# Reordering of the seven-product feed-forward stage: slot order of gate and up columns, operand combination passes, scratch tile choice and reload start

A Trainium2 kernel in Tile, reviewed for correctness before it was run.

## The reference

~~~python
import jax, jax.numpy as jnp
from jax import lax
import numpy as np
D_MODEL = 1024
BATCH = 1
SEQ = 1024
DEPTH = 1
D_MIX = D_MODEL
GDN_HEADS = 4
GDN_HEAD_DIM = 128
GDN_WIDTH = GDN_HEADS * GDN_HEAD_DIM
POOL_WINDOWS = (2, 4, 8, 16)
POOL_GROUPS = len(POOL_WINDOWS)
POOL_WIDTH = D_MIX - GDN_WIDTH
POOL_GROUP_DIM = POOL_WIDTH // POOL_GROUPS
CONV_K = 4
CHUNK = 64
D_FF = ((8 * D_MODEL // 3 + 255) // 256) * 256
D_IN = 4 * GDN_WIDTH + 2 * GDN_HEADS + POOL_WIDTH
N_MOD = 9
EPS = 1e-6
kernel_name = "hybrid_gdn_pool_macaron_adaln"
def rms_norm(x, gain):
    xf = x.astype(jnp.float32)
    y = xf * lax.rsqrt(jnp.mean(xf * xf, axis=-1, keepdims=True) + EPS)
    return (y * gain.astype(jnp.float32)).astype(x.dtype)
def l2_normalize(x):
    xf = x.astype(jnp.float32)
    return xf * lax.rsqrt(jnp.sum(xf * xf, axis=-1, keepdims=True) + EPS)
def modulate(h, shift, scale):
    return h * (1 + scale[:, None, :]) + shift[:, None, :]
def swiglu(h, w_gate, w_up, w_down):
    return (jax.nn.silu(h @ w_gate) * (h @ w_up)) @ w_down
def causal_depthwise_conv_silu(x, w):
    C = x.shape[-1]
    y = lax.conv_general_dilated(
        x, w[:, None, :].astype(x.dtype), window_strides=(1,), padding=[(CONV_K - 1, 0)],
        dimension_numbers=("NWC", "WIO", "NWC"), feature_group_count=C)
    return jax.nn.silu(y)
def gated_delta_rule_chunked(q, k, v, g, beta):
    B, T, H, Dk = q.shape
    Dv = v.shape[-1]
    N = T // CHUNK
    def chunks(t):
        t = t.reshape((B, N, CHUNK, H) + t.shape[3:])
        return jnp.moveaxis(t, 3, 1)
    q, k, v, g, beta = chunks(q), chunks(k), chunks(v), chunks(g), chunks(beta)
    g_cum = jnp.cumsum(g, axis=-1)
    causal = jnp.tril(jnp.ones((CHUNK, CHUNK), dtype=bool))
    strict = jnp.tril(jnp.ones((CHUNK, CHUNK), dtype=bool), -1)
    diff = g_cum[..., :, None] - g_cum[..., None, :]
    decay = jnp.where(causal, jnp.exp(jnp.where(causal, diff, 0.0)), 0.0)
    k_beta = k * beta[..., None]
    m = jnp.where(strict, jnp.einsum("bhnid,bhnjd->bhnij", k_beta, k) * decay, 0.0)
    a = m + jnp.eye(CHUNK, dtype=m.dtype)
    u = lax.linalg.triangular_solve(a, v * beta[..., None], left_side=True, lower=True)
    w = lax.linalg.triangular_solve(a, k_beta * jnp.exp(g_cum)[..., None], left_side=True, lower=True)
    intra = jnp.einsum("bhnid,bhnjd->bhnij", q, k) * decay
    g_last = g_cum[..., -1:]
    q_dec = q * jnp.exp(g_cum)[..., None]
    k_dec = k * jnp.exp(g_last - g_cum)[..., None]
    chunk_decay = jnp.exp(g_last[..., 0])
    xs = tuple(jnp.moveaxis(t, 2, 0) for t in (q_dec, k_dec, u, w, intra, chunk_decay))
    def step(S, inp):
        qd, kd, un, wn, an, cd = inp
        v_new = un - jnp.einsum("bhck,bhkv->bhcv", wn, S)
        o = jnp.einsum("bhck,bhkv->bhcv", qd, S) + jnp.einsum("bhij,bhjv->bhiv", an, v_new)
        S = S * cd[..., None, None] + jnp.einsum("bhck,bhcv->bhkv", kd, v_new)
        return S, o
    S0 = jnp.zeros((B, H, Dk, Dv), jnp.float32)
    _, o = lax.scan(step, S0, xs)
    return jnp.transpose(o, (1, 0, 3, 2, 4)).reshape(B, T, H, Dv)
def multiscale_causal_pool(p):
    B, T, _ = p.shape
    pf = p.astype(jnp.float32).reshape(B, T, POOL_GROUPS, POOL_GROUP_DIM)
    cs0 = jnp.concatenate([jnp.zeros_like(pf[:, :1]), jnp.cumsum(pf, axis=1)], axis=1)
    t1 = jnp.arange(1, T + 1, dtype=jnp.float32)
    outs = []
    for gi, win in enumerate(POOL_WINDOWS):
        cur = cs0[:, 1:, gi]
        lag = jnp.concatenate(
            [jnp.zeros((B, win - 1, POOL_GROUP_DIM), jnp.float32), cs0[:, :T - win + 1, gi]], axis=1)
        cnt = jnp.minimum(t1, win)[None, :, None]
        outs.append((cur - lag) / cnt - pf[:, :, gi])
    return jnp.stack(outs, axis=2)
def setup_inputs(seed: int = 0) -> dict:
    key = jax.random.key(seed)
    ks = jax.random.split(key, 24)
    f32 = jnp.float32
    L, D = DEPTH, D_MODEL
    def nrm(k, shape, scale):
        return jax.random.normal(k, shape, f32) * scale
    def gain(k, shape):
        return 1.0 + 0.02 * jax.random.normal(k, shape, f32)
    dt = jnp.exp(jax.random.uniform(ks[11], (L, GDN_HEADS), f32, np.log(1e-3), np.log(1e-1)))
    return {
        "x": nrm(ks[0], (BATCH, SEQ, D), 1.0),
        "c": nrm(ks[1], (BATCH, D), 1.0),
        "w_ada": nrm(ks[2], (L, D, N_MOD * D), 0.5 * D ** -0.5),
        "b_ada": nrm(ks[3], (L, N_MOD * D), 0.01),
        "norm_ffn1": gain(ks[4], (L, D)),
        "ffn1_gate": nrm(ks[5], (L, D, D_FF), D ** -0.5),
        "ffn1_up": nrm(ks[6], (L, D, D_FF), D ** -0.5),
        "ffn1_down": nrm(ks[7], (L, D_FF, D), D_FF ** -0.5),
        "norm_mix": gain(ks[8], (L, D)),
        "w_in": nrm(ks[9], (L, D, D_IN), D ** -0.5),
        "conv_w": nrm(ks[10], (L, CONV_K, 3 * GDN_WIDTH), CONV_K ** -0.5),
        "a_log": jnp.log(jax.random.uniform(ks[12], (L, GDN_HEADS), f32, 1.0, 16.0)),
        "dt_bias": dt + jnp.log(-jnp.expm1(-dt)),
        "gdn_norm": gain(ks[13], (L, GDN_HEAD_DIM)),
        "pool_w": nrm(ks[14], (L, POOL_GROUPS, POOL_GROUP_DIM, POOL_GROUP_DIM), POOL_GROUP_DIM ** -0.5),
        "pool_scale": gain(ks[15], (L, POOL_WIDTH)),
        "w_out": nrm(ks[16], (L, D_MIX, D), D_MIX ** -0.5),
        "norm_ffn2": gain(ks[17], (L, D)),
        "ffn2_gate": nrm(ks[18], (L, D, D_FF), D ** -0.5),
        "ffn2_up": nrm(ks[19], (L, D, D_FF), D ** -0.5),
        "ffn2_down": nrm(ks[20], (L, D_FF, D), D_FF ** -0.5),
        "final_norm": gain(ks[21], (D,)),
    }
def reference(x, c, w_ada, b_ada, norm_ffn1, ffn1_gate, ffn1_up, ffn1_down, norm_mix, w_in, conv_w,
              a_log, dt_bias, gdn_norm, pool_w, pool_scale, w_out, norm_ffn2, ffn2_gate, ffn2_up,
              ffn2_down, final_norm):
    B, T, _ = x.shape
    H, Dh, GW = GDN_HEADS, GDN_HEAD_DIM, GDN_WIDTH
    split_at = [3 * GW, 4 * GW, 4 * GW + H, 4 * GW + 2 * H]
    for l in range(DEPTH):
        mod = (jax.nn.silu(c) @ w_ada[l] + b_ada[l]).reshape(B, N_MOD, D_MODEL)
        h = modulate(rms_norm(x, norm_ffn1[l]), mod[:, 0], mod[:, 1])
        x = x + 0.5 * mod[:, 2][:, None, :] * swiglu(h, ffn1_gate[l], ffn1_up[l], ffn1_down[l])
        h = modulate(rms_norm(x, norm_mix[l]), mod[:, 3], mod[:, 4])
        proj = h @ w_in[l]
        qkv, z, b_raw, a_raw, p = jnp.split(proj, split_at, axis=-1)
        qkv = causal_depthwise_conv_silu(qkv, conv_w[l])
        q, k, v = jnp.split(qkv, 3, axis=-1)
        q = l2_normalize(q.reshape(B, T, H, Dh)) * (Dh ** -0.5)
        k = l2_normalize(k.reshape(B, T, H, Dh))
        v = v.reshape(B, T, H, Dh).astype(jnp.float32)
        beta = jax.nn.sigmoid(b_raw.astype(jnp.float32))
        g = -jnp.exp(a_log[l].astype(jnp.float32)) * jax.nn.softplus(
            a_raw.astype(jnp.float32) + dt_bias[l].astype(jnp.float32))
        o = gated_delta_rule_chunked(q, k, v, g, beta)
        o = rms_norm(o, gdn_norm[l]) * jax.nn.silu(z.reshape(B, T, H, Dh).astype(jnp.float32))
        gdn_out = o.reshape(B, T, GW).astype(x.dtype)
        pooled = multiscale_causal_pool(p)
        pooled = jnp.einsum("btgi,gio->btgo", pooled, pool_w[l].astype(jnp.float32))
        pool_out = (pooled.reshape(B, T, POOL_WIDTH) * pool_scale[l].astype(jnp.float32)).astype(x.dtype)
        mixed = jnp.concatenate([gdn_out, pool_out], axis=-1) @ w_out[l]
        x = x + mod[:, 5][:, None, :] * mixed
        h = modulate(rms_norm(x, norm_ffn2[l]), mod[:, 6], mod[:, 7])
        x = x + 0.5 * mod[:, 8][:, None, :] * swiglu(h, ffn2_gate[l], ffn2_up[l], ffn2_down[l])
    return rms_norm(x, final_norm)
_drawn_inputs = setup_inputs
def setup_inputs(seed=0):
    import zlib
    import numpy as np
    out = dict(_drawn_inputs(seed))
    spreads = {}
    factors = {'b_ada': 5.518,
     'norm_ffn1': 8.0,
     'norm_mix': 8.0,
     'a_log': 2.745,
     'gdn_norm': 38.744,
     'pool_scale': 28.714,
     'norm_ffn2': 40.699,
     'final_norm': 7.84}
    for name, (base, spread) in spreads.items():
        noise = np.random.default_rng([zlib.crc32(name.encode()), seed]).standard_normal(out[name].shape)
        drawn = base * np.exp(spread * noise) if base else spread * noise
        out[name] = __import__('jax').numpy.asarray(drawn.astype(out[name].dtype))
    for name, factor in factors.items():
        out[name] = (out[name] * factor).astype(out[name].dtype)
    return out
~~~

## The kernel before

This version passed the check below.

Parts that the change does not touch are left out, as marked.

~~~python
from contextlib import ExitStack
import concourse.bass as bass
import concourse.tile as tile
from concourse import mybir
from concourse._compat import with_exitstack
from concourse.masks import make_identity
F32 = mybir.dt.float32
F32R = mybir.dt.float32r
AF = mybir.ActivationFunctionType
ALU = mybir.AluOpType
AX = mybir.AxisListType
P = 128
D = 1024
T = 1024
HT = 512
KT = D // P
DFF = 2816
NH = 4
NBH = 4
EPS = 1e-6
NPAIR = DFF // (2 * P)
NS = NPAIR - 1
SLOTS = ("p1", "p2", "p5", "p6", "p3", "p7", "q4")
WINDOWS = (2, 4, 8, 16)
class Order:
    HOP = 0.2
    SAME = 0.13
    TABLE = 1.3
    def __init__(self, **free):
        self.left = dict(free)
        self.flags, self.tasks, self.events = set(), [], []
# ... lines 32 to 59 left out
    def run(self):
# ... lines 61 to 63 left out
        while self.tasks:
# ... lines 65 to 71 left out
            for task in self.tasks:
# ... lines 73 to 77 left out
                elif a[0] == "flag":
                    if a[1] not in self.flags:
                        continue
                    key = (task["ready"], task["rank"], task["seq"], task)
                elif a[0] == "wait":
                    key = (task["ready"], task["rank"], task["seq"], task)
                else:
# ... lines 85 to 100 left out
            if a[0] == "need":
                self.left[a[1]] -= a[2]
                self.step(task, at, at)
            elif a[0] in ("flag", "wait"):
                self.step(task, at, at)
            else:
# ... lines 107 to 119 left out
):
# ... lines 121 to 131 left out
    V, S, G, PE = Pin(nc.vector, "V"), Pin(nc.scalar, "S"), Pin(nc.gpsimd, "G"), Pin(nc.tensor, "PE")
# ... lines 133 to 136 left out
    const = ctx.enter_context(tc.tile_pool(name="const", bufs=1))
    apool = ctx.enter_context(tc.tile_pool(name="apool", bufs=1))
    hpool = ctx.enter_context(tc.tile_pool(name="hpool", bufs=1))
    gpool = ctx.enter_context(tc.tile_pool(name="gpool", bufs=1))
    rawp = ctx.enter_context(tc.tile_pool(name="rawp", bufs=4))
    splitp = ctx.enter_context(tc.tile_pool(name="splitp", bufs=6))
    work = ctx.enter_context(tc.tile_pool(name="work", bufs=2))
    small = ctx.enter_context(tc.tile_pool(name="small", bufs=4))
    psum = ctx.enter_context(tc.tile_pool(name="psum", bufs=2, space=bass.MemoryType.PSUM))
    dram = ctx.enter_context(tc.tile_pool(name="dram", bufs=1, space=bass.MemoryType.DRAM))
    def bank(tag="mm"):
        bufs = {"mm": 2, "aux": 3, "rec": 1, "po": 2}[tag]
        return psum.tile([P, HT], F32, tag=tag, bufs=bufs, name=nm(tag))
    def pm():
        return work.tile([P, HT], F32, tag="pm", bufs=4, name=nm("pm"))
    def cvt(n=HT):
        return work.tile([P, n], F32, tag="cv", bufs=4, padded_shape=[P, 528], name=nm("cv"))
    def gtile(i, dt=F32):
        return gpool.tile([P, HT], dt, tag=f"G{i}", name=nm(f"G{i}"))
    def atile(i, dt=F32):
        return apool.tile([P, HT], dt, tag=f"A{i}", name=nm(f"A{i}"))
    def htile(k, h):
        return hpool.tile([P, 2, HT], F32R, tag=f"H{k}_{h}", name=nm(f"H{k}_{h}"))
    def cst(shape, name):
        return const.tile(shape, F32, tag=name, name=name)
# ... lines 162 to 165 left out
    mgt = const.tile([P, P], F32R, tag="mgt", name="mgt")
# ... lines 167 to 169 left out
    LEVELS = [16, 32, 64]
# ... lines 171 to 193 left out
    A = {}
    def load_x(h):
        if h == 0:
            for n in range(4):
                t = hpool.tile([P, D], F32, tag=f"H{n}_1", name=nm("x"))
# ... lines 199 to 224 left out
    def rms_x(ss):
        rx = small.tile([P, 4], F32, tag="rx", bufs=2, name=nm("rx"))
# ... lines 227 to 232 left out
    def spread_x(diag):
        ps = bank("aux")
        PE.matmul(ps, lhsT=ones, rhs=diag, start=True, stop=True)
        R = work.tile([P, HT], F32, tag="U", bufs=4, name=nm("R"))
# ... lines 237 to 251 left out
    class Quarter:
        def __init__(self, q):
            self.q, self.tiles, self.acc = q, [], None
            for k in range(KT):
                if q == 0:
                    t = apool.tile([P, 2, 256], F32, tag=f"A{8 + k}", name=nm("adah"))
                elif k % 2 == 0:
                    pair = hpool.tile([P, 2, 2, 256], F32, tag=f"H{4 + k // 2}_{q % 2}", name=nm("adah"))
# ... lines 260 to 264 left out
        def multiply(self, E, ks):
            for k in ks:
# ... lines 267 to 269 left out
                elif E is V:
                    self.acc = work.tile([P, 2, 256], F32, tag="U", bufs=4, name=nm("ada"))
                    V.tensor_scalar(self.acc, raw, col, None, op0=ALU.mult)
                elif self.acc:
                    t = cvt().rearrange("p (j m) -> p j m", j=2)
                    S.mul(t, raw, col)
                    G.tensor_tensor(self.acc, self.acc, t, op=ALU.add)
                else:
                    self.acc = work.tile([P, 2, 256], F32, tag="U", bufs=4, name=nm("ada"))
# ... lines 279 to 294 left out
        def reduce(self, ps):
            self.red = small.tile([P, 4], F32, tag="red", name=nm("red"))
# ... lines 297 to 307 left out
    def unit_load(src):
        raw = rawp.tile([P, 4, P], F32, tag="raw", name=nm("raw"))
        nc.sync.dma_start(out=raw[:, : src.shape[1]], in_=src)
        return raw
    def unit_high(raw, n=4):
        ws = splitp.tile([P, 2, 4, P], F32R, tag="split", name=nm("split"))
# ... lines 314 to 326 left out
    def first_units(cols3):
        return [lambda w=w, j=j, u=u: wunit(w.rearrange("a (k p) f -> p (a k) f", p=P)[:, 4 * u : 4 * u + 4, j * P : (j + 1) * P]) for u in range(2) for w, j in cols3]
    def wcol(w, j, off=0):
        return [wunit(src) for src in wsrc(w, j, off)]
# ... lines 331 to 334 left out
    def three(ps, ws, j, mv, first, last):
        for e, (a, b) in enumerate(((0, 0), (0, 1), (1, 0))):
            yield ("PE", 0.2153)
            PE.matmul(ps, lhsT=ws[:, a, j], rhs=mv[b], start=first and e == 0, stop=last and e == 2)
# ... lines 339 to 341 left out
    H, XN = {}, {}
    def ad():
        return work.tile([P, HT], F32, tag="ad", bufs=6, name=nm("ad"))
    def ztile(dt=F32):
        return work.tile([P, HT], dt, tag="zs", bufs=4, name=nm("zs"))
    def utile(dt=F32):
        return work.tile([P, HT], dt, tag="U", bufs=4, name=nm("U"))
    def xtile(k, h):
        if k >= KT // 2:
            return gtile(8 + 2 * (k - KT // 2) + h)
        return pm() if h else ad()
    def column_sums(parts, ps):
        for n in range(parts[0].shape[1] // P):
            for e, t in enumerate(parts):
                PE.matmul(ps[:, n : n + 1], lhsT=t[:, n * P : (n + 1) * P], rhs=ones[:, 0:1], start=(e == 0), stop=(e == len(parts) - 1))
    def column_rms(parts, tag="aux"):
        ps = bank(tag)
        column_sums(parts, ps)
        n = parts[0].shape[1] // P
        r = small.tile([P, 4], F32, tag="rx", bufs=2, name=nm("rx"))[:, :n]
# ... lines 362 to 368 left out
    def modulate_steps(h, R, i, src, ks=range(KT), lag=2):
        pend = []
        def low():
            xn, b, ht = pend.pop(0)
            V.scalar_tensor_tensor(ht[:, 1], xn, b, ht[:, 0].bitcast(F32), op0=ALU.add, op1=ALU.subtract)
        def step(k):
            r = R() if callable(R) else R
            xn = XN[k, h] = xtile(k, h)
            a, b = acol[i][:, k : k + 1], mod[3 * i][:, k : k + 1]
            V.scalar_tensor_tensor(xn, src[k, h], a, r, op0=ALU.mult, op1=ALU.mult)
# ... lines 379 to 381 left out
            pend.append((xn, b, ht))
            while pend and (len(pend) > lag or k == ks[-1]):
                low()
        return [lambda k=k: step(k) for k in ks]
    def modulate(*args):
        for f in modulate_steps(*args):
            f()
    def sq_add(parts, src, upto=KT):
        i = len(parts)
        sq = work.tile([P, HT], F32, tag="U", bufs=4, name=nm("acc")) if i == 0 else cvt()
        sq = sq[:, : src.shape[1]]
# ... lines 393 to 413 left out
    def first_mm(h, ks, js=range(4)):
        order = ((0, 0), (0, 1), (1, 0))
        for k in ks:
            for e, (a, b) in enumerate(order):
                for f, m, _ in [first[j] for j in js]:
                    if (f, m, h) in pss:
# ... lines 420 to 431 left out
    ss = [small.tile([P, 2, 4], F32, tag="xss", bufs=2, name=nm("xss")) for h in range(2)]
# ... lines 433 to 483 left out
    for f, m in ((0, 0), (0, 1), (1, 0)):
        pss[f, m, 1] = bank("aux")
    for k, step in enumerate(modulate_steps(1, R1, 0, A, range(0, 4), 1)):
        step()
        if k < 3:
# ... lines 489 to 514 left out
    for h in range(2):
        for d in range(KT):
            xpark[d, h] = dram.tile([P, HT], F32, tag=f"xpark{d}_{h}", name=nm("xpark"))
# ... lines 518 to 525 left out
    XD = {}
    zt = cvt()
    V.memset(zt, 0.0)
    for par in range(2):
        for h in range(2):
            XD[par, h] = dram.tile([4 * 16512], F32, tag=f"xd{par}{h}", name=f"xd{par}{h}")
# ... lines 532 to 535 left out
    wbs = const.tile([P, KT, 16], F32R, tag="wbs", name="wbs")
# ... lines 537 to 542 left out
    gparts = [const.tile([P, NH, 8], F32R, tag=f"gg{e}", name=f"gg{e}") for e in range(2)]
# ... lines 544 to 547 left out
    b4 = [P, NBH, P]
    order = Order(mm=0, aux=0, rec=1, po=0, cv=4, pm=0, U=4, zs=4, raw=4, split=4, tmp=16, ad=2, lane=2)
    spawn, put, mark = order.spawn, order.put, order.set
    def need(what, n=1):
        return ("need", what, n)
    def flag(*key):
        return ("flag", key)
    def v4(t):
        return t.rearrange("p (n j) -> p n j", n=NBH)
    def bc_cols(cl):
        return cl.unsqueeze(2).broadcast_to(b4)
    def bc_mask(m):
        return m.unsqueeze(1).broadcast_to(b4)
    def sm(shape, tag, bufs=3):
        return work.tile(shape, F32, tag=tag, bufs=bufs, name=nm(tag))
    def gset(hd, i, h):
        j = 2 * i + h
        if hd % 2 == 0:
            return atile(12 + j) if j < 4 else gtile(j - 4)
        return gtile(4 + j)
    free = list(range(16))
    def temp(dt=F32):
        i = free.pop(0)
        return i, atile(i, dt)
    def release(i):
        free.append(i)
        put("tmp")
    def arrive(key, us=2.5):
        yield ("wait", us)
        mark(key)
    def ada_load(j, ch, k, cell):
        yield ("D", 0.5)
        cell.append(ad())
        nc.sync.dma_start(out=cell[0], in_=wav[:, k, j * D + ch * 512 : j * D + ch * 512 + 512])
        yield ("wait", 2.5)
        mark(("ad", j, ch, k))
    def ada_loads(seq, cells):
        for j, ch in seq:
            yield need("ad")
            cells[j, ch] = ad()
            for k in range(KT):
                yield need("ad")
                cells[j, ch, k] = []
                spawn(ada_load(j, ch, k, cells[j, ch, k]), 4)
    def ada_tasks():
# ... lines 593 to 595 left out
        for j, ch in seq:
            for k in range(KT):
                yield flag("ad", j, ch, k)
                raw, acc = cells[j, ch, k][0], cells[j, ch]
                yield ("V", 0.66 if k else 0.4)
                if k == 0:
                    V.tensor_scalar(acc, raw, cs[:, 0:1], None, op0=ALU.mult)
                else:
                    V.scalar_tensor_tensor(acc, raw, cs[:, k : k + 1], acc, op0=ALU.mult, op1=ALU.add)
                put("ad")
            yield need("aux")
            yield ("PE", 0.43)
            ps = bank("aux")
            for i in range(4):
                PE.transpose(blk(ps, i), blk(acc, i), ident)
            put("ad")
            yield ("V", 0.8)
            red = small.tile([P, 4], F32, tag="red", name=nm("red"))
# ... lines 614 to 626 left out
    def late_task():
        yield flag("W", 0, 9, "p1")
        yield ("D", 2.0)
        nc.sync.dma_start(out=wba, in_=w_in.rearrange("a (k p) f -> p (a k) f", p=P)[:, :, 2048:2056])
# ... lines 631 to 641 left out
    combos, ring, made, gdram, wsplit, wraw, sums, refs = {}, {}, {}, {}, {}, {}, {}, {}
    plans = []
    for st in range(2):
        wg, wu, wd = gates[st]
        todo = []
        for j in range(1, NPAIR):
            for m, w in enumerate((wg, wu)):
                todo.append({"kind": "gu"[m], "j": j, "nk": 4, "w": w, "up": m})
        at = [0] * 4
        for t in range(2 * NS):
            d = t % 4
            hi = min(NS, t + 1, at[d] + 4)
            if at[d] < hi:
                todo.append({"kind": "d", "d": d, "lo": at[d], "nk": hi - at[d], "w": wd})
                at[d] = hi
        plans.append(todo)
    NP1 = 2 * (NPAIR - 1)
    last_use = {p: max(n for n, e in enumerate(plans[0]) if e["kind"] == "d" and e["lo"] <= p < e["lo"] + e["nk"]) for p in range(NS)}
    def wblock(e, i, j):
        if e["kind"] == "d":
            v = e["w"].rearrange("a (f p) d -> p (a f) d", p=P)
            return v[:, 2 * e["lo"] + j : 2 * (e["lo"] + e["nk"]) : 2, (2 * e["d"] + i) * P : (2 * e["d"] + i + 1) * P]
        v = e["w"].rearrange("a (k p) f -> p (a k) f", p=P)
        return v[:, 4 * j : 4 * j + 4, (2 * e["j"] + i) * P : (2 * e["j"] + i + 1) * P]
    slots = [(0, v) for v in SLOTS[:6]]
    for n in range(1, len(plans[0])):
        slots += [(n, "p1"), (n - 1, "q4")] + [(n, v) for v in SLOTS[1:6]]
    slots.append((len(plans[0]) - 1, "q4"))
    def drop(st, n, b):
        refs[st, n, b] -= 1
        if refs[st, n, b] == 0:
            put("cv" if n % 2 else "raw")
    def seven_raws(st):
        for n, e in enumerate(plans[st]):
            tag = "cv" if n % 2 else "raw"
            for b in ("11", "21", "22", "12"):
                yield need(tag)
                yield ("D", 0.5)
                raw = cvt() if n % 2 else rawp.tile([P, HT], F32, tag="raw", name=nm("raw"))
                raw = raw.rearrange("p (k f) -> p k f", f=P)[:, : e["nk"]]
                nc.sync.dma_start(out=raw, in_=wblock(e, int(b[0]) - 1, int(b[1]) - 1))
                wraw[st, n, b] = raw
                refs[st, n, b] = {"11": 3, "12": 2, "21": 2, "22": 2}[b]
                spawn(arrive(("raw", st, n, b)), 3)
    def seven_splits(st):
        for n, v in slots:
            yield need("split")
            spawn(split_weights(st, n, v), 3)
    def split_weights(st, n, v):
        nk = plans[st][n]["nk"]
        tt, cp = 0.08 + 0.13 * nk, 0.1 + 0.105 * nk
        plain = {"p1": "11", "p2": "12", "q4": "22"}
        def wr(b):
            return wraw[st, n, b]
        def sm4():
            return pm().rearrange("p (k f) -> p k f", f=P)[:, :nk]
        if v in plain:
            yield flag("raw", st, n, plain[v])
            src = wr(plain[v])
        else:
            a, b, op = {"p5": ("21", "22", ALU.add), "p6": ("p5", "11", ALU.subtract), "p3": ("12", "p6", ALU.subtract), "p7": ("11", "21", ALU.subtract)}[v]
            for x in (a, b):
                yield flag("sum" if x[0] == "p" else "raw", st, n, x)
            yield need("pm")
            yield ("V", tt)
            src = sm4()
            V.tensor_tensor(src, *(sums[st, n, x] if x[0] == "p" else wr(x) for x in (a, b)), op=op)
            sums[st, n, v] = src
            refs[st, n, v] = 2 if v in ("p5", "p6") else 1
            for x in (a, b):
                if x[0] == "p":
# ... lines 713 to 717 left out
        ws = splitp.tile([P, 2, 4, P], F32R, tag="split", name=nm("split"))
# ... lines 719 to 727 left out
    def dropsum(st, n, v):
        refs[st, n, v] -= 1
        if refs[st, n, v] == 0:
            put("pm")
    def seven(st):
        banks = {}
        for n, v in slots:
            e = plans[st][n]
            if v in ("p1", "p2", "p5"):
                tag = "mm" if v == "p1" else "po"
                yield need(tag)
                banks[n, v] = bank(tag)
            elif v != "p3":
                yield flag("read", st, n, {"p6": "p1", "p7": "p6", "q4": "p7"}[v])
            else:
                yield flag("read", st, n, "p5")
            ps = banks[n, {"p2": "p2", "p5": "p5", "p3": "p5"}.get(v, "p1")]
            yield flag("W", st, n, v)
            ws = wsplit[st, n, v]
            for k in range(e["nk"]):
# ... lines 748 to 750 left out
                else:
                    if v in ("p5", "p6", "p7", "q4"):
                        yield flag("B", st, v, k)
                        mv = combos[st, v, k]
                    else:
                        ht = H[k + (0 if v == "p1" else 4), 1 if v == "p3" else 0]
                        mv = ht[:, 0], ht[:, 1]
                for i, (a, b) in enumerate(((0, 0), (0, 1), (1, 0))):
                    yield ("PE", 0.2267)
                    PE.matmul(ps, lhsT=ws[:, a, k], rhs=mv[b], start=k == i == 0 and v in ("p1", "p2", "p5"), stop=k == e["nk"] - 1 and i == 2, skip_group_check=True)
            put("split")
            if n == NP1 - 1:
                mark(("vfree", st, v))
            if e["kind"] == "d":
                for p in range(e["lo"], e["lo"] + e["nk"]):
                    if last_use[p] == n:
                        mark(("gfree", st, p, v))
                        if v == "p5" and p + 4 >= NS:
                            put("U")
                            put("zs")
            spawn({"g": gate_read, "u": up_read, "d": down_read}[e["kind"]](st, n, v, ps, banks), 0.8)
    def gate_read(st, n, v, ps, banks):
        j = plans[st][n]["j"]
        key = {"p2": (0, 0), "p3": (0, 1), "q4": (1, 0), "p7": (1, 1)}
        if v in ("p1", "p5", "p6"):
            yield need("tmp")
            yield ("S", 0.52)
            sums[st, n, v] = temp()
            S.copy(sums[st, n, v][1], ps)
            mark(("read", st, n, v))
            return
        if v == "q4":
            yield need("tmp")
            yield ("S", 0.52, "Silu")
# ... lines 785 to 787 left out
        else:
            other = {"p2": "p1", "p3": "p6", "p7": "p5"}[v]
            yield flag("read", st, n, other)
            i, t = sums[st, n, other]
            yield ("V", 0.6)
            V.tensor_tensor(t, t, ps, op=ALU.add)
            if v == "p7":
                mark(("read", st, n, v))
            else:
                put("po")
# ... lines 798 to 801 left out
    def up_read(st, n, v, ps, banks):
        j = plans[st][n]["j"]
        key = {"p2": (0, 0), "p3": (0, 1), "q4": (1, 0), "p7": (1, 1)}
        if v in ("p1", "p5", "p6"):
            yield need("tmp")
            yield ("S", 0.52)
            sums[st, n, v] = temp()
            S.copy(sums[st, n, v][1], ps)
            mark(("read", st, n, v))
            return
        if v == "q4":
            yield flag("silu", st, j, key[v])
            i, t = made["s", st, j, key[v]]
# ... lines 815 to 817 left out
        else:
            other = {"p2": "p1", "p3": "p6", "p7": "p5"}[v]
            yield flag("read", st, n, other)
            i, t = sums[st, n, other]
            yield ("V", 0.6)
            V.tensor_tensor(t, t, ps, op=ALU.add)
            if v == "p7":
                mark(("read", st, n, v))
            else:
                put("po")
# ... lines 828 to 834 left out
    def down_read(st, n, v, ps, banks):
        d = 2 * plans[st][n]["d"]
        todo = {"p1": (0, 0), "p2": (0, 0), "p5": (1, 1), "p6": (0, 1), "p3": (0, 1), "p7": (1, 1), "q4": (1, 0)}[v]
        a = d + todo[0], todo[1]
        yield flag("mod", 8 if st else 2)
# ... lines 840 to 842 left out
        if v in ("p2", "p3"):
            put("po")
        elif v == "q4":
            put("mm")
        else:
            mark(("read", st, n, v))
        if n == len(plans[st]) - 1 or d // 2 not in [e["d"] for e in plans[st][n + 1 :]]:
            mark(("summed", st, a, v))
    def silu_task(st, j, f, h, ps, tag):
# ... lines 852 to 864 left out
    def first_tag(f, m, h):
        return "aux" if h else ("po" if f else "mm")
    def first_rest():
        yield need("mm")
        ps = bank()
        for k in range(KT):
            yield from three(ps, (up1, w0[1, 1])[k // 4], k % 4, (H[k, 1][:, 0], H[k, 1][:, 1]), k == 0, k == KT - 1)
            if k < 4:
                mark(("b12", 0, k))
            if k % 4 == 3:
                put("split")
        spawn(glu_task(0, 0, 1, 1, ps, "mm"), 0.8)
    def combine_task(st):
        shift = mod[6 * st]
        if st:
            for k in range(KT):
                for h in range(2):
                    yield flag("H", 2, k, h)
        yield ("V", 0.1)
        db = cst([P, 4], f"db{st}")
        V.tensor_tensor(db, shift[:, 4:8], shift[:, 0:4], op=ALU.subtract)
        for k in range(KT // 2):
            xa, xb, xc, xd = XN[k, 0], XN[k, 1], XN[k + 4, 0], XN[k + 4, 1]
            b = shift[:, k + 4 : k + 5]
            for i in range(4):
                yield ("V", 0.62)
                if i == 0:
                    V.tensor_tensor(xa, xb, xa, op=ALU.subtract)
                elif i == 1:
                    V.scalar_tensor_tensor(xb, xd, db[:, k : k + 1], xb, op0=ALU.add, op1=ALU.subtract)
                elif i == 2:
                    V.scalar_tensor_tensor(xd, xd, b, xa, op0=ALU.add, op1=ALU.subtract)
                else:
                    V.scalar_tensor_tensor(xc, xc, b, xd, op0=ALU.add, op1=ALU.subtract)
            for v, src in (("p5", xa), ("p6", xd), ("q4", xc), ("p7", xb)):
                spawn(combo_split(st, k, v, src), 1.6)
    def combo_split(st, k, v, src):
        if v == "p5":
            yield need("U")
            yield need("zs")
        elif v == "q4":
            yield flag("b12", st, k)
        elif v == "p7":
            for x in ("p6", "q4"):
                yield flag("B", st, x, k)
        yield ("S", 0.52)
        if v == "p5":
            mv = utile(F32R), ztile(F32R)
        elif v == "p6":
            mv = gtile(2 * k, F32R), gtile(2 * k + 1, F32R)
        elif v == "q4":
            ht = htile(k, 1)
            mv = ht[:, 0], ht[:, 1]
        else:
            mv = gtile(8 + 2 * k, F32R), gtile(9 + 2 * k, F32R)
        S.copy(mv[0], src)
        yield ("V", 0.6)
        V.tensor_tensor(mv[1], src, mv[0].bitcast(F32), op=ALU.subtract)
        if v in ("p5", "p7"):
            put("ad" if v == "p5" else "pm")
        combos[st, v, k] = mv
        mark(("B", st, v, k))
    def parts_task(st, j):
        key = [(f, h) for f in range(2) for h in range(2)]
        for x in key:
            yield flag("glu", st, j, x)
        g = {x: made["g", st, j, x] for x in key}
        if j == NS:
            todo = [(x, g[x]) for x in key]
        else:
            t = []
            for i in range(4):
                if i != 2:
                    yield need("tmp")
                yield ("G", 1.25)
                t.append(g[0, 1] if i == 2 else temp())
                a, b = ((g[0, 1], g[0, 0]), (g[1, 1], t[0]), (g[1, 1], g[0, 1]), (g[1, 0], t[1 if i == 3 else 0]))[i]
                G.tensor_tensor(t[i][1], a[1], b[1], op=ALU.subtract)
            todo = [("p1", g[0, 0]), ("p2", g[1, 0]), ("p5", t[0]), ("p6", t[1]), ("p3", g[1, 1]), ("p7", t[2]), ("q4", t[3])]
        for v, src in todo:
            yield need("lane")
# ... lines 946 to 949 left out
    def part_task(st, j, v, i, src, ihi, hi):
# ... lines 951 to 955 left out
        to = gdram[st, j, v] = dram.tile([P, 2, HT], F32, tag=f"g{j}_{v}", name=nm("gd"))
        for e, t in enumerate((hi, lo)):
            yield ("D", 0.5)
            nc.sync.dma_start(out=to[:, e], in_=t.bitcast(F32))
# ... lines 960 to 964 left out
    def ring_task(st):
        for p in range(NPAIR):
            r = p % 4
            for v in SLOTS if p < NS else ((0, 0), (0, 1), (1, 0), (1, 1)):
                place = v if p < NS else {(0, 0): "p1", (1, 0): "p2", (1, 1): "p3", (0, 1): "q4"}[v]
                if p < 4:
                    yield flag("vfree", st, place)
                else:
                    yield flag("gfree", st, p - 4, place)
                yield flag("gd", st, p, v)
                yield ("D", 0.5)
                src = gdram[st, p, v]
                if place in ("p5", "p6", "p7"):
                    mv = (utile(F32R), ztile(F32R)) if place == "p5" else tuple(gtile((0 if place == "p6" else 8) + 2 * r + e, F32R) for e in range(2))
                    nc.sync.dma_start(out=mv[0].bitcast(F32), in_=src[:, 0])
                    yield ("D", 0.5)
                    nc.sync.dma_start(out=mv[1].bitcast(F32), in_=src[:, 1])
                else:
                    ht = htile(r + (4 if place in ("p2", "p3") else 0), 1 if place in ("p3", "q4") else 0)
                    nc.sync.dma_start(out=ht.bitcast(F32), in_=src)
                    mv = ht[:, 0], ht[:, 1]
                key = (st, p, v) if p < NS else (st, p, *v)
                ring[key] = mv
                spawn(arrive(("G", *key), 3.0), 3)
    def rest_task(st):
        yield flag("read", st, NP1 - 1, "p1")
        for t in range(4):
            for d in (2 * t, 2 * t + 1):
                for h in range(2):
                    while d + 8 * h not in free or (("cut", st) not in order.flags and len(free) < 4):
                        yield ("wait", 0.5)
                    free.remove(d + 8 * h)
                    order.left["tmp"] -= 1
                    yield ("D", 0.5)
                    A[d, h] = atile(d + 8 * h)
                    nc.sync.dma_start(out=A[d, h], in_=rest[st][d, h])
                    spawn(arrive(("rest", st, (d, h))), 3)
    def last_src(wd, dp):
        return wd.rearrange("a (f p) d -> p (a f) d", p=P)[:, 2 * NS : 2 * NS + 2, 2 * dp * P : (2 * dp + 2) * P]
    def load2(src):
        raw = rawp.tile([P, 2, 2 * P], F32, tag="raw", name=nm("raw"))
        nc.sync.dma_start(out=raw, in_=src)
        return raw
    def wunit2(src):
        raw = load2(src)
        ws = splitp.tile([P, 2, 2, 2 * P], F32R, tag="split", name=nm("split"))
        S.copy(ws[:, 0], raw)
# ... lines 1012 to 1014 left out
    def last_pair():
        for h in range(2):
            for d in range(KT):
# ... lines 1018 to 1021 left out
                for f in range(2):
                    yield flag("G", 0, NS, f, h)
                    for e, (a, b) in enumerate(((0, 0), (0, 1), (1, 0))):
                        yield ("PE", 0.2267)
                        PE.matmul(ps, lhsT=u[:, a, f, (d % 2) * P : (d % 2 + 1) * P], rhs=ring[0, NS, f, h][b], start=f == e == 0, stop=f == 1 and e == 2)
# ... lines 1027 to 1030 left out
    def last_read(ps, d, h):
        for v in {(0, 0): ("p2",), (0, 1): ("p3",), (1, 0): ("q4",), (1, 1): ("p7",)}[d % 2, h]:
            yield flag("summed", 0, (d, h), v)
        yield ("V", 0.66)
# ... lines 1035 to 1038 left out
        park[d, h] = dram.tile([P, HT], F32, tag=f"park{d}_{h}", name=nm("park"))
# ... lines 1040 to 1046 left out
    def unit_split(key):
# ... lines 1048 to 1050 left out
        ws = splitp.tile([P, 2, *raw.shape[1:]], F32R, tag="split", name=nm("split"))
# ... lines 1052 to 1057 left out
    def raws_task(units):
        yield from seven_raws(0)
        for dp in range(4):
            yield need("raw")
            spawn(unit_raw(("last", dp), last_src(ffn1_down, dp), load2), 3)
        for i, src in enumerate(units):
            yield need("raw")
            spawn(unit_raw(i, src, unit_load), 3)
        yield from seven_raws(1)
    def splits_task(units):
        yield from seven_splits(0)
        for key in [("last", dp) for dp in range(4)] + list(range(len(units))):
            yield need("split")
            spawn(unit_split(key), 3)
        yield from seven_splits(1)
    def low_task(k, h, i, xn):
# ... lines 1074 to 1080 left out
        if i == 1:
            put("pm")
        mark(("H", i, k, h))
    def square_task(st, h, i, parts, src):
        yield need("cv" if i else "U")
        yield ("S", 0.52)
        sq = cvt() if i else work.tile([P, HT], F32, tag="U", bufs=4, name=nm("acc"))
# ... lines 1088 to 1095 left out
    def norm_task(h, i, parts, src, rank):
# ... lines 1097 to 1104 left out
        r = small.tile([P, 4], F32, tag="rx", bufs=2, name=nm("rx"))
# ... lines 1106 to 1113 left out
        R = bank("aux")
        PE.matmul(R, lhsT=ones, rhs=diag, start=True, stop=True)
        put("cv")
        for k in range(KT):
            if i == 1:
                yield need("pm")
            elif k < KT // 2:
                yield need("pm" if h else "ad")
            elif h == 0:
                yield flag("mix", 3, 1)
            yield ("V", 0.66)
            xn = pm() if i == 1 else xtile(k, h)
            XN[k, h] = xn
            V.scalar_tensor_tensor(xn, src[k, h], acol[i][:, k : k + 1], R, op0=ALU.mult, op1=ALU.mult)
            if i == 2:
# ... lines 1129 to 1137 left out
    def gates_task():
        for h in range(2):
            yield flag("ba", h)
        yield need("aux")
        yield need("pm")
        yield ("PE", 0.4)
        ps = bank("aux")
        for n in range(8):
            PE.transpose(ps[:, n * 16 : n * 16 + 16], bas[n // 4][0:16, (n % 4) * P : (n % 4 + 1) * P], ident[0:16, 0:16])
        gt = pm()
        off = [192]
        sb = gt[:, 0:128].rearrange("p (n j) -> p n j", j=16)
# ... lines 1150 to 1163 left out
        ax = t32()
        V.scalar_tensor_tensor(ax, xx, -1.0, xx, op0=ALU.mult, op1=ALU.max)
        nea = gt[:, 400:404]
        yield ("S", 0.22, "Exp")
# ... lines 1168 to 1179 left out
        V.scalar_tensor_tensor(pl, pl, 2.0, s1, op0=ALU.add, op1=ALU.mult)
        V.tensor_scalar(xx, xx, 0.0, None, op0=ALU.max)
        V.tensor_tensor(xx, xx, pl, op=ALU.add)
        V.tensor_scalar(nea, nea, -1.0, None, op0=ALU.mult)
# ... lines 1184 to 1188 left out
        S.activation(beta, bv, AF.Sigmoid)
        put("pm")
        yield need("aux")
        yield ("PE", 0.35)
        ps = bank("aux")
        gv = gg.rearrange("p h n -> p (h n)")
        for i, m in enumerate((mle, mgt.bitcast(F32), ones)):
            PE.matmul(ps[:, i * 32 : i * 32 + 32], lhsT=m, rhs=gv, start=True, stop=True)
        yield ("S", 0.13, "Exp")
# ... lines 1198 to 1202 left out
    def decay_task(hd, h):
        ns = slice(4 * h, 4 * h + 4)
        yield flag("gg")
        yield need("pm", 2)
        rhs = []
        for e in range(2):
            yield ("G", 1.0)
            rhs.append(work.tile([P, HT], F32R, tag="pm", bufs=4, name=nm("pm")))
# ... lines 1211 to 1214 left out
        for e in range(2):
            PE.matmul(ps, lhsT=mgt, rhs=rhs[e], start=(e == 0), stop=(e == 1))
        put("pm")
        dec = pm()
        yield ("S", 0.48, "Exp")
        S.activation(dec, ps, AF.Exp)
# ... lines 1221 to 1225 left out
    def pre_task(hd, h):
# ... lines 1227 to 1299 left out
        U = sm([P, HT], "U", 4)
        V.tensor_tensor(U, psk, dec, op=ALU.mult)
        put("aux")
        put("pm")
        st["ud"] = dram.tile([4 * 16512], F32, tag=f"ud{h}", bufs=2, name=nm("ud"))
        yield ("D", 0.5)
# ... lines 1306 to 1319 left out
    def base_task(hd):
# ... lines 1321 to 1323 left out
        Xs = [gset(hd, 2, h) for h in range(2)]
        ub, xb, tb = (t[0:64, o : o + 256].rearrange("p (r c) -> p r c", c=16) for t, o in ((Xs[0], 0), (Xs[0], 256), (Xs[1], 0)))
        yield ("D", 1.0)
        for h in range(2):
            nc.sync.dma_start(out=ub[32 * h : 32 * h + 32], in_=diag_blocks(gst[hd][h]["ud"]))
        G.affine_select(out=xb, in_=ones16, pattern=[[1, 16], [-1, 16]], compare_op=ALU.is_equal, fill=0.0, base=0, channel_multiplier=0)
        yield ("wait", 1.7)
        for j in range(15, 0, -1):
            shp = [64, j, 16 - j]
            t = tb[:, 0:j, j:16]
            yield ("V", 0.13)
            V.tensor_tensor(t, ub[:, 0:j, j : j + 1].broadcast_to(shp), xb[:, j : j + 1, j:16].broadcast_to(shp), op=ALU.mult)
            yield ("V", 0.13)
            V.tensor_tensor(xb[:, 0:j, j:16], xb[:, 0:j, j:16], t, op=ALU.subtract)
        yield ("D", 1.0)
        for h in range(2):
            nc.sync.dma_start(out=diag_blocks(XD[hd % 2, h]), in_=xb[32 * h : 32 * h + 32])
        yield ("wait", 2.0)
        yield ("D", 1.0)
# ... lines 1343 to 1348 left out
    def level_task(hd, h):
        yield flag("base", hd, h)
        yield flag("pre", hd, h)
        U, X = gst[hd][h]["U"], gst[hd][h]["X"]
        yield need("pm")
        for i in range(4, 7):
            if i < 6:
                yield ("V", 0.6)
                XT = pm() if i == 4 else XT
# ... lines 1358 to 1394 left out
    def rec_task():
        for hd in range(NH):
            for h in range(2):
# ... lines 1398 to 1405 left out
                for n in range(4):
# ... lines 1407 to 1414 left out
                    R = sm([P, P], "Rr", 2)
# ... lines 1416 to 1492 left out
    def z_task(ps, hd, h):
        yield need("zs")
        yield ("S", 0.48, "Silu")
        zs[hd, h] = work.tile([P, HT], F32, tag="zs", bufs=4, name=nm("zs"))
# ... lines 1497 to 1550 left out
    def out_task(ps, d, h):
# ... lines 1552 to 1557 left out
        rest[1][d, h] = dram.tile([P, HT], F32, tag=f"rest{d}_{h}", name=nm("rest"))
# ... lines 1559 to 1568 left out
    OUT_ORDER = (7, 6, 5, 0, 1, 2, 4, 3)
    OUT_TILES = ((0, 1, 2, 3, 14, 15, 12, 13), (4, 5, 6, 7, 10, 11, 8, 9))
    OUT_AFTER = {14: 6, 12: 5, 4: 1, 6: 2, 10: 4, 8: 3}
    BANKS = (("po", "po", "mm"), ("mm", "aux", "aux"))
# ... lines 1573 to 1700 left out
    def mid2(piece, d, parts):
# ... lines 1702 to 1712 left out
        def turn():
            for n in range((hi - lo) // P):
# ... lines 1715 to 1717 left out
                if i == 3:
                    st["sb"][n] = work.tile([P, HT], F32, tag="zs", bufs=4, name=nm("fin"))
# ... lines 1720 to 1760 left out
_INS = ['x', 'c', 'w_ada', 'b_ada', 'norm_ffn1', 'ffn1_gate', 'ffn1_up', 'ffn1_down', 'norm_mix', 'w_in', 'conv_w',
        'a_log', 'dt_bias', 'gdn_norm', 'pool_w', 'pool_scale', 'w_out', 'norm_ffn2', 'ffn2_gate', 'ffn2_up',
        'ffn2_down', 'final_norm']
def kernel(**inputs):
# ... lines 1765 to 1769 left out
    for name in _INS:
        a = _np.ascontiguousarray(inputs[name])
        arrays[f"in_{name}"] = a
        args.append(nc.dram_tensor(f"in_{name}", a.shape, mybir.dt.from_np(a.dtype), kind="ExternalInput").ap())
    args.append(nc.dram_tensor("out_0", (1, T, D), F32, kind="ExternalOutput").ap())
# ... lines 1775 to 1779 left out
~~~

## The change

The gate and up products of one column pair now run side by side, product by product. Each bank's mid-accumulation read is therefore covered by the other column's matmuls. The combined activations are built pass by pass over all k, so every p5 operand exists early. Scratch tiles are taken from the indices that the residual reload needs last, and that reload starts once p7 of the last gate/up column has been issued.

~~~diff
--- before.py
+++ after.py
@@ -566,9 +566,10 @@
             return atile(12 + j) if j < 4 else gtile(j - 4)
         return gtile(4 + j)
     free = list(range(16))
     def temp(dt=F32):
-        i = free.pop(0)
+        i = max(free, key=lambda i: (i % 8, i))
+        free.remove(i)
         return i, atile(i, dt)
     def release(i):
         free.append(i)
         put("tmp")
@@ -662,10 +663,11 @@
             v = e["w"].rearrange("a (f p) d -> p (a f) d", p=P)
             return v[:, 2 * e["lo"] + j : 2 * (e["lo"] + e["nk"]) : 2, (2 * e["d"] + i) * P : (2 * e["d"] + i + 1) * P]
         v = e["w"].rearrange("a (k p) f -> p (a k) f", p=P)
         return v[:, 4 * j : 4 * j + 4, (2 * e["j"] + i) * P : (2 * e["j"] + i + 1) * P]
-    slots = [(0, v) for v in SLOTS[:6]]
-    for n in range(1, len(plans[0])):
+    slots = [(n + m, v) for n in range(0, NP1, 2) for v in SLOTS for m in range(2)]
+    slots += [(NP1, v) for v in SLOTS[:6]]
+    for n in range(NP1 + 1, len(plans[0])):
         slots += [(n, "p1"), (n - 1, "q4")] + [(n, v) for v in SLOTS[1:6]]
     slots.append((len(plans[0]) - 1, "q4"))
     def drop(st, n, b):
         refs[st, n, b] -= 1
@@ -882,12 +884,12 @@
                     yield flag("H", 2, k, h)
         yield ("V", 0.1)
         db = cst([P, 4], f"db{st}")
         V.tensor_tensor(db, shift[:, 4:8], shift[:, 0:4], op=ALU.subtract)
-        for k in range(KT // 2):
-            xa, xb, xc, xd = XN[k, 0], XN[k, 1], XN[k + 4, 0], XN[k + 4, 1]
-            b = shift[:, k + 4 : k + 5]
-            for i in range(4):
+        for i, v in enumerate(("p5", "p7", "p6", "q4")):
+            for k in range(KT // 2):
+                xa, xb, xc, xd = XN[k, 0], XN[k, 1], XN[k + 4, 0], XN[k + 4, 1]
+                b = shift[:, k + 4 : k + 5]
                 yield ("V", 0.62)
                 if i == 0:
                     V.tensor_tensor(xa, xb, xa, op=ALU.subtract)
                 elif i == 1:
@@ -895,10 +897,9 @@
                 elif i == 2:
                     V.scalar_tensor_tensor(xd, xd, b, xa, op0=ALU.add, op1=ALU.subtract)
                 else:
                     V.scalar_tensor_tensor(xc, xc, b, xd, op0=ALU.add, op1=ALU.subtract)
-            for v, src in (("p5", xa), ("p6", xd), ("q4", xc), ("p7", xb)):
-                spawn(combo_split(st, k, v, src), 1.6)
+                spawn(combo_split(st, k, v, (xa, xb, xd, xc)[i]), 1.4)
     def combo_split(st, k, v, src):
         if v == "p5":
             yield need("U")
             yield need("zs")
@@ -919,10 +920,13 @@
             mv = gtile(8 + 2 * k, F32R), gtile(9 + 2 * k, F32R)
         S.copy(mv[0], src)
         yield ("V", 0.6)
         V.tensor_tensor(mv[1], src, mv[0].bitcast(F32), op=ALU.subtract)
-        if v in ("p5", "p7"):
-            put("ad" if v == "p5" else "pm")
+        if v == "p7":
+            put("pm")
+        elif v == "p6":
+            yield flag("B", st, "p5", k)
+            put("ad")
         combos[st, v, k] = mv
         mark(("B", st, v, k))
     def parts_task(st, j):
         key = [(f, h) for f in range(2) for h in range(2)]
@@ -986,9 +990,9 @@
                 key = (st, p, v) if p < NS else (st, p, *v)
                 ring[key] = mv
                 spawn(arrive(("G", *key), 3.0), 3)
     def rest_task(st):
-        yield flag("read", st, NP1 - 1, "p1")
+        yield flag("vfree", st, "p7")
         for t in range(4):
             for d in (2 * t, 2 * t + 1):
                 for h in range(2):
                     while d + 8 * h not in free or (("cut", st) not in order.flags and len(free) < 4):
~~~

## The check

The check is the build for the chip, then a run in the instruction-level simulator with its race detector on. The run must end, and the outputs must be finite and agree with the reference within bounds. The ways it can end:

A. it passes
B. a data race: two accesses to the same memory (SBUF, PSUM or DRAM) that nothing orders, a PSUM bank conflict among them
C. a semaphore race: a wait that different increments can meet, or an increment or clear that is not ordered with a wait and can change what the wait sees
D. deadlock or hang: instructions wait on each other for ever, whether the build finds the cycle, the simulator stops, or the run times out
E. NaN or inf turns up in an output or on the way
F. wrong values: finite, but they differ from the reference by more than the check allows
G. a read of memory that was never written or still holds another tile's data, or an access out of bounds
H. the build refuses the kernel: no space, an operand or instruction that the hardware rules do not allow, or a check of the builder such as low-precision accumulation
I. the chip stops the program with an error

## The review, before the run

**Slot list.** `NPAIR` is 11, `NS` is 10 and `NP1` is 20. Each stage has 20 gate/up entries and 13 down entries. The pairs (0,1) to (18,19) give 140 slots. The tail from n=20 keeps its old form, so every (n, v) occurs once. `seven` and `seven_splits` walk the same list. For each v, n=19 still comes after n=18, so `mark(("vfree", st, v))` still follows the last use of that operand.

**PSUM.** A pair holds two `mm` banks from p1 to q4. Its p2 banks take both `po`; p5(n) gets one back after the V read of p2(n), and p3 continues in the p5 bank. Two and two fit. p6, p7 and q4 each wait on the previous read of their own column. `start` is set only for p1, p2 and p5, each on its own bank. The Trainium skill's PSUM page says such a start clears that bank only, so interleaving two columns cannot lose a partial sum.

**First bank grants.** q4 operands need `b12` from `first_rest`, which needs an `mm` bank. `seven` could want both. After taking one it must run p1(0) before asking again.

**Combination passes.** Pass 1 reads the original xd before pass 2 overwrites it. Pass 2 reads xa and pass 3 reads the new xd. The tuple `(xa, xb, xd, xc)[i]` matches p5, p7, p6, q4. xa now outlives the p5 split, and `put("ad")` moved to p6 behind `flag("B", st, "p5", k)`, so all xa readers are issued first. There is still one put per k. p7 overwrites the tiles of xc and xd only after B of p6 and q4. p5 waits only for U and zs, so no cycle forms.

**Weights.** Even n uses 4 `raw` and odd n uses 4 `cv`, so one pair fits exactly. The reference counts 3/2/2/2 match the uses. For `pm`, p5(n), p5(n+1), p6(n), p6(n+1) peak at 4, and each p6 frees its p5. An early p7 frees its own tile after its split.

**Start of stage 1.** p5(0) and p5(1) hold `pm` until p6 gets a split, and four `pm` are needed by `norm_task` for h=1. p5 is now the fifth split request instead of the third. By then nearly all first-pair units must have been consumed, which requires the h=1 operands and so their `pm`. This is safe if those units serve both halves.

**Least trusted place.** The dictionary `sums` holds both weight sums and `gate_read`/`up_read` temps under (st, n, "p5") and (st, n, "p6"). The p6 weight sum must be issued before the p5 bank copy replaces its entry.
- In steady state p6(n) is spawned when p1(n) is consumed. That is three 2.7 us slots before p5(n) starts.
- At the stage start `pm` is zero and arrives from the four p7 splits within roughly 4 us. After the p5(0) sum come its S and V split and 2.7 us of matmuls, at least 5 us in all. p6(0) needs about the third `pm` and one V step. The margin is a few microseconds and holds.

**Scratch tiles.** `max(free, ...)` followed by `remove` takes exactly one free index, and `need("tmp")` guards an empty list. Interleaving lowers the peak, because GLU results release their partners earlier. About 7 for a pair plus 9 for the previous parts is at most 16.

**Reload.** By `vfree` p7, the p1, p5 and p6 copies of both columns are done, since p7 waits on read p6 and p3 on read p5. Only the gate's q4 temp and the last parts' high halves remain. `len(free) < 4` leaves three tiles for them until "cut". The elided lines that set "cut" are assumed to follow the last temp.

**Numerics.** The same operations act on the same operands; only issue order changes. Tile derives the real waits from the accesses.

Chances: A 81%, B 2%, C 1%, D 7%, E 1%, F 3%, G 2%, H 3%, I 0%.

Forecast: A

## The result

The version passed the check.

## An earlier try

An earlier version of this change deadlocked:

~~~text
DeadlockException: Deadlock detected!
Tile raw_277_1191 (needed by I-1192, InstDMACopy from kernel.py::684) is waiting for a slot of tag 'raw' of pool 'rawp' (bufs=4); all of that tag's slots are held by raw_199_914, raw_202_921, raw_203_923, raw_206_931.
Tile cv_303_1300 (needed by I-1301, InstDMACopy from kernel.py::684) is waiting for a slot of tag 'cv' of pool 'work' (bufs=4); all of that tag's slots are held by cv_209_941, cv_212_949, cv_215_958, cv_218_968.
Tile ad_224_990 (needed by I-991, InstDMACopy from kernel.py::582) is waiting for a slot of tag 'ad' of pool 'work' (bufs=6); all of that tag's slots are held by ad_100_481, ad_114_521, ad_201_918, ad_220_975, ad_222_982, ad_84_391.
If the tiles on a line above must be live at the same time, raise bufs= for their tag or give some of them another tag.
  line 1776, in kernel: with tile.TileContext(nc) as tc:
~~~

From that version to this one:

~~~diff
--- before.py
+++ after.py
@@ -915,20 +915,23 @@
             mv = gtile(2 * k, F32R), gtile(2 * k + 1, F32R)
         elif v == "q4":
             ht = htile(k, 1)
             mv = ht[:, 0], ht[:, 1]
         else:
             mv = gtile(8 + 2 * k, F32R), gtile(9 + 2 * k, F32R)
         S.copy(mv[0], src)
         yield ("V", 0.6)
         V.tensor_tensor(mv[1], src, mv[0].bitcast(F32), op=ALU.subtract)
-        if v in ("p5", "p7"):
-            put("ad" if v == "p5" else "pm")
+        if v == "p7":
+            put("pm")
+        elif v == "p6":
+            yield flag("B", st, "p5", k)
+            put("ad")
         combos[st, v, k] = mv
         mark(("B", st, v, k))
     def parts_task(st, j):
         key = [(f, h) for f in range(2) for h in range(2)]
         for x in key:
             yield flag("glu", st, j, x)
         g = {x: made["g", st, j, x] for x in key}
         if j == NS:
             todo = [(x, g[x]) for x in key]
~~~

## Which parts matter

Each of these was run through the same check:

- the change without its part at lines 570 to 570 (from `i = free.pop(0)`) of the kernel before: passed the check
- the change without its part at lines 666 to 667 (from `slots = [(0, v) for v in SLOTS[:6]]`) of the kernel before: passed the check

## Why

**The `ad` tiles decide it.** For k below 4, `xtile(k, 0)` returns `ad()`, so `xa` lives in one of the six `ad` slots. Before the change, all four steps for one k were issued together, and the p5 split was spawned after them. A `put("ad")` in that split therefore came after the last read of `xa`.

The pass order breaks that. The p5 split is now spawned in pass 0, while `V.scalar_tensor_tensor(xd, xd, b, xa, ...)` reads `xa` two passes later. The version printed here returns the credit in the p6 split. That split is spawned after the pass-2 read of the same k, and it waits on `yield flag("B", st, "p5", k)` for the p5 split's two reads. At the put, every reader of that `xa` is already in the code, and there is still one put per k.

**The earlier try** differs in this place alone: it kept the put in p5. In code order `xa` is written, pass 0 and the p5 split follow, the credit comes back, and `ada_load` issues its DMA. The pass-2 read of `xa` can come after that DMA.

The DMA I-991 fills ad_224_990 and waits for an `ad` slot. Its six holders have lower numbers, so they were created earlier in the code. A holder that is an `xa` is freed only after its pass-2 read.

For this to be a cycle, something must keep that read behind the DMA. The likely link is `ada_tasks`, whose Vector multiply reads the loaded tile and can stand ahead of pass 2 on a Vector engine kept in code order. The waits for raw_277_1191 and cv_303_1300 belong to later instructions, which fits weight splits stuck behind the same stall.

**Other operands of the passes.**
- `xb` (tag `pm`) is last read by the p7 split itself, so its put may stay there.
- p7 writes the tiles of `xc` and `xd`. It waits on `B` of p6 and q4. The last reader of `xc` is the q4 split; the last readers of `xd` are the p6 split and the pass-3 step, after which the q4 split is spawned. Without that wait, p7 could be issued before passes 2 and 3.

**Mid-accumulation reads.** p6, p7 and q4 add into the p1 bank after it is read. `yield flag("read", st, n, {"p6": "p1", "p7": "p6", "q4": "p7"}[v])` is keyed by n, so each column waits for its own read. A key without n would let one column's matmul be issued before its own bank was copied, and the copy would hold one product too many. `start` is set only on p1, p2 and p5, each with its own bank; a pair holds two `mm` and at most two `po` at a time, which is what there is.

**Weight sums.** `sums[st, n, "p5"]` holds the weight sum, and later the bank copy. With six split slots, p6(n) is requested once the slot six places earlier is consumed. p5(n) ends four slots after that, against five before the change. Twelve matmuls at 0.2267 give 2.7 us a slot, so in steady state about 10.9 us remain in the model.

**Parts left out.** With `i = free.pop(0)` restored, the check passes. With the old slot list restored, it passes too. So neither the index choice nor the paired order is needed for the rest of the change to pass.

**Not settled.** `Pin` and the lines that set "cut" are not visible, and the six `ad` holders are not matched to k. Restoring only the old combination order, or only the old `rest_task` flag, was not run.

## On a chip

The pass leaves open whether the pairing hides the bank reads on a chip, because `Order` picks the issue order from fixed times written in the code and no run shown measured speed. The synchronised reads of an unfinished sum are permitted by the Trainium skill's PSUM page. For the accuracy of the split-float32 products on a chip, nothing is shown.

## The review in hindsight

The forecast was right. The deciding step was "`put("ad")` moved to p6 behind `flag("B", st, "p5", k)`, so all xa readers are issued first", which is exactly the difference between this version and the deadlocked try. The PSUM, reference-count and operand-overwrite checks also agree with the code.

One real flaw is the ranking. The review called `sums` the least trusted place, although it found about 8 us between the p6 spawn and the start of p5 in steady state, and a few microseconds at the stage start. The `ad` credit got two sentences, with no word on what a put left in p5 would do. The argument for the start of stage 1 ends in "This is safe if those units serve both halves", a condition left unproved.

## What to carry to other kernels

When a loop is turned from item by item into pass by pass, list the last reader of every operand again and move each slot credit behind it. A credit returned before a later read is in the code can let a new tile claim a slot whose release stands further down, and the build can end in a deadlock, as the earlier try did. Check that the flags protecting a reused accumulator or tile are keyed by the item, so that interleaving two items cannot satisfy one with the other's event.
